# A change to a kernel

A Trainium2 kernel in raw Bass. Each change is traced through the code before it is run; then its result is given, and at the end why.

## The inputs

From the reference program:

~~~python
D_MODEL = 1024
BATCH = 1
SEQ = 256
DEPTH = 1
GRID_W = 64
CTX_LEN = 256
N_HEADS = 6
QK_NOPE_DIM = 128
QK_ROPE_DIM = 64
V_HEAD_DIM = 128
Q_LORA_RANK = 384
KV_LORA_RANK = 256
MLA_WIDTH = N_HEADS * V_HEAD_DIM
FOURIER_GROUPS = 4
FOURIER_GROUP_DIM = 64
FOURIER_WIDTH = FOURIER_GROUPS * FOURIER_GROUP_DIM
MIX_WIDTH = MLA_WIDTH + FOURIER_WIDTH
IN_PROJ_WIDTH = FOURIER_WIDTH + Q_LORA_RANK + KV_LORA_RANK + QK_ROPE_DIM
ROPE_BASE = 10000.0
Q_BLOCK = 128
N_EXPERTS = 32
TOP_K = 4
D_FF = 1024
SWIGLU_LIMIT = 7.0
SWIGLU_ALPHA = 1.702
EXPERT_BLOCK = 128
RMS_EPS = 1e-6
N_MOD = 6
D_A = D_MODEL // 2
GMLP_GROUPS = 4
GMLP_CHUNK = 128
D_B = D_MODEL // 2
CONV_WIDTH = 31
HEAD_DIM = 64
N_HEADS_2 = D_MODEL // 128
D_C = N_HEADS_2 * HEAD_DIM
MOBA_BLOCK = 256
MOBA_TOPK = 3
Q_CHUNK = 128
N_BRANCH = 3
D_BRANCH = 512
W_IN_COLS = 3 * D_A + 3 * D_B + 4 * D_C + N_BRANCH * D_MODEL
ALPHA = (2 * DEPTH) ** 0.25
BETA = (8 * DEPTH) ** -0.25
LN_EPS = 1e-5
DEPTH_3 = 2
N_MOD_3 = 9
def setup_inputs(seed=0):
    out = dict(first_inputs(seed))
    for name, value in second_inputs(seed + 1).items():
        if name != "x":
            out[name + "_2"] = value
    for name, value in third_inputs(seed + 2).items():
        if name != "x":
            out[name + "_3"] = value
    return out
def setup_inputs(seed=0):
    import zlib
    import numpy as np
    out = dict(_drawn_inputs(seed))
    spreads = {}
    factors = {'norm_ffn_post': 2.742,
     'norm_q_lat': 6.343,
     'b_gate': 8.0,
     'b_up': 8.0,
     'b_down': 8.0,
     'mod_b_3': 5.453,
     'norm_g_3': 3.539,
     'pool_scale_3': 6.277,
     'diff_lambda_3': 8.0,
     'diff_subln_g_3': 7.573}
    for name, (base, spread) in spreads.items():
        noise = np.random.default_rng([zlib.crc32(name.encode()), seed]).standard_normal(out[name].shape)
        drawn = base * np.exp(spread * noise) if base else spread * noise
        out[name] = jnp.asarray(drawn.astype(out[name].dtype))
    for name, factor in factors.items():
        out[name] = (out[name] * factor).astype(out[name].dtype)
    return out
~~~

## The kernel

This version passes the check below. Parts that the changes do not touch are left out, as marked.

~~~python
from contextlib import ExitStack, contextmanager
import concourse.bass as bass
import numpy as np
from concourse import mybir
F32 = mybir.dt.float32
F32R = mybir.dt.float32r
I32 = mybir.dt.int32
ALU = mybir.AluOpType
ACT = mybir.ActivationFunctionType
AX = mybir.AxisListType.X
P = 128
D = 1024
SEQ = 256
TT = SEQ // P
# ... lines 15 to 18 left out
H_MLA, NOPE, ROPE, VDIM = 6, 128, 64, 128
# ... lines 20 to 22 left out
E, TOPK, DFF = 32, 4, 1024
# ... lines 24 to 26 left out
ROWS = 4
# ... lines 28 to 32 left out
WINDOWS = (2, 4, 8, 16)
# ... lines 34 to 43 left out
class Signal:
    def __init__(self, nc, name, unit=1):
        self.sem, self.unit = nc.alloc_semaphore(name=name), unit
        self.sent, self.seen, self.turn, self.base = 0, {}, 0, 0
    def up(self):
        self.sent += self.unit
        return self.sem, self.unit
    def own(self, back=0):
        return self.sem, self.turn + (self.sent - back * self.unit)
    def next(self, eng, n=1):
        who = eng.engine
        self.seen[who] = self.seen.get(who, self.base) + n * self.unit
        return self.sem, self.turn + self.seen[who]
# ... lines 57 to 65 left out
        before = [(s.sent, s.seen.get(eng.engine, s.base)) for s, _ in per_turn]
# ... lines 67 to 77 left out
class Core:
    def __init__(self, ctx, nc, ins, out):
        self.nc, self.ins, self.out, self.ctx = nc, ins, out, ctx
# ... lines 81 to 83 left out
        sb = lambda name, shape: ctx.enter_context(nc.sbuf_tensor(name, shape, F32))
        self.stage_signals, self.family_signals = [], {}
        self.x = sb("x", [P, TT, D])
        self.hT = sb("hT", [P, KT, SEQ])
# ... lines 88 to 114 left out
    def column(self, name, at=0, n=1):
        a = self.vec[name] + at
        return self.cols[:, a:a + n]
    def claim(self, pe, b):
        if self.filled[b].sent:
            pe.wait_ge(self.emptied[b].sem, self.filled[b].turn + self.filled[b].sent)
    def read(self, eng, b):
        return self.emptied[b].sem, self.filled[b].turn + self.filled[b].seen[eng.engine]
    def copied(self, pe, *banks):
        for b in banks:
            pe.wait_ge(self.emptied[b].sem, self.filled[b].turn + self.filled[b].sent)
class Stage:
    def __init__(self, core, name, family=None):
        self.core, self.nc, self.name, self.ctx, self.family = core, core.nc, name, ExitStack(), family
# ... lines 129 to 135 left out
    def sb(self, name, shape, dtype=F32):
        return self.ctx.enter_context(self.nc.sbuf_tensor(f"{self.name}_{name}", shape, dtype))
    def sem(self, name, unit=1):
        if self.family is not None and name in self.core.family_signals:
            signal = self.core.family_signals[name]
            signal.base, signal.seen = signal.sent, {}
            return signal
        signal = Signal(self.nc, f"{self.name}_{name}", unit)
        if self.family is not None:
            self.core.family_signals[name] = signal
        self.core.stage_signals.append(signal)
        return signal
# ... lines 148 to 151 left out
class RowTiles:
    def __init__(self, core, st, groups, home):
        self.core, self.tiles = core, []
# ... lines 155 to 160 left out
        for tile, landed, rows, _, group, a in self.tiles:
# ... lines 162 to 169 left out
    def tensor(self, pe, b, first, end):
        at = self.tiles[first][3]
        for tile, landed, rows, column, group, _ in self.tiles[first:end]:
# ... lines 173 to 180 left out
        self.core, self.nc, self.ins = core, core.nc, core.ins
# ... lines 182 to 195 left out
        nc, core = self.nc, self.core
# ... lines 197 to 225 left out
class SideSums:
    def __init__(self, st, w, first, n_pieces, acc, n_turns, slot=None, bias=None):
        self.st, self.rows, self.acc, self.first = st, KT // 2, acc, first
        self.per_turn = n_pieces // n_turns
        self.n_pieces, self.before, self.n_turns = n_pieces, n_pieces % n_turns, n_turns
# ... lines 231 to 241 left out
        self.turn = [(x, self.per_turn) for x in self.loads + self.w_used] + [(self.step, (2 * KT - 2) * self.per_turn)]
    def gpsimd(self, pool, ready=None):
        def load(s, cols):
            self.st.nc.gpsimd.dma_start(self.slot[s][:], self.w[:, s * self.rows:(s + 1) * self.rows, cols])\
                .then_inc(*self.w_in[s].up())
# ... lines 247 to 278 left out
class Norm:
    def __init__(self, st, x, hT, scale=None, shift=None, tag="", normalise=False, xn=None,
                 squared=False):
        self.st, self.x, self.hT, self.scale, self.shift = st, x, hT, scale, shift
        self.normalise, self.squared = normalise or scale is not None, squared
# ... lines 284 to 307 left out
        nc, core = self.st.nc, self.st.core
# ... lines 309 to 342 left out
        nc, core = self.st.nc, self.st.core
# ... lines 344 to 356 left out
    def tensor(self, pe, wait=True):
        nc, core = self.st.nc, self.st.core
# ... lines 359 to 374 left out
class RmsResidual:
    def __init__(self, st, banks, row, y, junk):
        self.st, self.banks, self.row, self.y, self.junk = st, banks, row, y, junk
        self.small = st.sb("post_small", [P, 4, TT])
        self.sq = st.sb("post_sq", [P, TT, 2])
        self.squared, self.total, self.root, self.inv, self.added = [st.sem(f"post_{n}") for n in (
            "squared", "total", "root", "inv", "added")]
    def parts(self):
# ... lines 383 to 385 left out
    def scalar(self, act):
        core, run = self.st.core, self.st.nc.scalar.activation
        core.load_root(act)
        for t, n, b, o in self.parts():
            act.wait_ge(*core.filled[b].next(act))
            run(self.junk[:, t, o], core.bank[b][:], ACT.Square, accum_out=self.sq[:, t, n:n + 1])\
                .then_inc(*self.squared.up())
# ... lines 393 to 397 left out
    def vector(self, dve):
        core, vec, small = self.st.core, self.st.nc.vector, self.small
        for t, n, b, o in self.parts():
            dve.wait_ge(*core.filled[b].next(dve))
            if n == 0:
                dve.wait_ge(*self.squared.next(dve, 2))
# ... lines 404 to 418 left out
def mla(core):
    nc, ins = core.nc, core.ins
    tab = ins["tables"]
    with Stage(core, "mla") as st:
# ... lines 423 to 481 left out
        with Stage(core, "mla_norm") as s0:
# ... lines 483 to 489 left out
            def _(sp):
# ... lines 491 to 495 left out
                for which in range(2):
                    sp.dma_start(brows[which:P:32, :], ins["b_mod"][0:4, :]).then_inc(*brows_in.up())
# ... lines 498 to 563 left out
        with Stage(core, "mla_heads") as s1:
# ... lines 565 to 585 left out
            post = RmsResidual(s1, (3, 4, 5, 6), apost, hidden, ctx_x)
# ... lines 587 to 602 left out
            at = {}
# ... lines 604 to 610 left out
            def free(what):
                return core.emptied[at[what][0]].up()
            def taken(eng, *whats):
                for what in whats:
                    b, n = at[what]
# ... lines 616 to 618 left out
            def _(pe):
                bank = core.bank
                for half in range(2):
                    pe.wait_ge(*w_in_in[half].next(pe))
                    for t in range(TT):
                        for n in range(2):
# ... lines 625 to 627 left out
                            for k in range(4 * half, 4 * half + 4):
                                last = nc.tensor.matmul(bank[b][:, 0:448], core.hT[:, k, t * P:(t + 1) * P],
# ... lines 630 to 646 left out
                for k in range(KT):
                    for s, src in enumerate((core.hT, ctx_hT)):
# ... lines 649 to 723 left out
                def turn(p):
                    taken(pe, ("rope", p))
                    core.claim(pe, 2)
                    fill(nc.tensor.matmul(bank[2][:, SEQ:], table("turn1"), rot[:, 0, :], start=True, stop=True),
                         2, ("turned", p))
# ... lines 729 to 736 left out
                def scores(p):
# ... lines 738 to 741 left out
                    for t in range(TT):
                        mine = slice(t * P, (t + 1) * P)
# ... lines 744 to 747 left out
                        for i in range(2):
                            b, rows = 3 + 2 * i + t, slice(i * ROPE, (i + 1) * ROPE)
# ... lines 750 to 796 left out
                turn(0)
# ... lines 798 to 807 left out
                turn(1)
# ... lines 809 to 814 left out
                turn(2)
# ... lines 816 to 822 left out
                early, late = (0, 1, 2, 3, 6, 7), (4, 5)
                out(0, early)
                values(2)
                out(1, early)
# ... lines 827 to 829 left out
                out(2, early + late)
                out(3, early + late)
# ... lines 832 to 834 left out
            def _(sp):
# ... lines 836 to 853 left out
                sp.dma_start(apost, ins["norm_attn_post"].partition_broadcast(P)).then_inc(*gain_in.up())
# ... lines 855 to 859 left out
                for m in range(2):
                    core.experts_w.load(sp, 0, m)
            @block.vector
            def _(dve):
# ... lines 864 to 892 left out
                for b in (5, 7):
                    src = ready(dve, ("ctx", b))
                    for h in range(2):
                        j = 2 * (b - 4) + h
                        op = vec.tensor_scalar(ctx_hT[:, j, :], src[:, h * SEQ:(h + 1) * SEQ], core.mod1[:, 3, j:j + 1],
                                               core.mod1[:, 2, j:j + 1], ALU.mult, ALU.add)
# ... lines 899 to 986 left out
                vec.tensor_copy(core.mod1[:, 4, :], src[:, 0:KT])
                vec.scalar_tensor_tensor(core.mod1[:, 5, :], src[:, KT:2 * KT], 1.0, pre["norm_ffn_pre"],
# ... lines 989 to 996 left out
                post.vector(dve)
            @block.scalar
            def _(act):
# ... lines 1000 to 1018 left out
                for t in range(TT):
                    src = ready(act, ("px", t, 1))
                    run(px[:, t, 448:], src[:, 0:448], ACT.Copy).then_inc(*free(("px", t, 1)))
                    if t == 0:
                        for b in (4, 6):
                            src = ready(act, ("ctx", b))
                            for h in range(2):
                                j = 2 * (b - 4) + h
                                op = run(ctx_hT[:, j, :], src[:, h * SEQ:(h + 1) * SEQ], ACT.Identity,
                                         scale=core.mod1[:, 3, j:j + 1], bias=core.mod1[:, 2, j:j + 1])
# ... lines 1029 to 1054 left out
                def exponents(p):
                    for i, t in BLOCKS:
                        n = (2 * p + i) * TT + t
                        act.wait_ge(*top.next(act))
                        run(prob[i][:, t, :], core.bank[at["scores", p, i, t][0]][:], ACT.Exp, bias=soft[:, 1, n:n + 1],
# ... lines 1060 to 1084 left out
                take_turned(2)
                for b in (3, 4, 5, 6):
                    core.filled[b].catch_up(act, 1)
                post.scalar(act)
class FirstItem:
    def __init__(self, st):
        self.h_rows = st.sb("h_rows", [P, TT, D])
# ... lines 1092 to 1099 stand in the diff
    return slice(first, first + (P - 1) * ROWS + 1, ROWS)
def route(core, item, gatesT, info, first_slot, expert_of, weights_of, n_items, ends_of, weights):
    nc, ins = core.nc, core.ins
    N = ITEMS + 1
    with Stage(core, "route") as st:
        wr, br = st.sb("wr", [P, KT, E]), st.sb("br", [P, E])
# ... lines 1106 to 1112 stand in the diff
        top8 = st.sb("top8", [P, TT, 8])
        some, need, neg_top, total, inv = [st.sb(n, [P, TT]) for n in ("some", "need", "neg_top", "total", "inv")]
        rounds, ends, past = [st.sb(n, [P, E]) for n in ("rounds", "ends", "past")]
        over_by = st.sb("over_by", [P, E, 4])
        column = st.sb("column", [P, 3])
        diagonal = st.sb("diagonal", [P, 2, N])
        owner = st.sb("owner", [P, N])
        step, topped, exped, gated, masked, chosen, listed = [st.sem(n) for n in (
            "step", "topped", "exped", "gated", "masked", "chosen", "listed")]
        logits_copied, x_copied, xs_done = st.sem("logits_copied"), st.sem("x_copied"), st.sem("xs_done")
        by_expert = lambda a: a.rearrange("p t e -> p e t")
        block = st.block()
        @block.sync
        def _(sp):
            table = lambda name, n: ins["tables"][:, AT[name]:AT[name] + n]
            sp.dma_start(wr[:], ins["w_router"].rearrange("(k p) n -> p k n", p=P)).then_inc(*w_in.up())
            sp.dma_start(br[:], ins["b_router"].partition_broadcast(P)).then_inc(*b_in.up())
# ... lines 1130 to 1140 stand in the diff
            norm.tensor(pe, wait=False)
            pe.wait_ge(*w_in.next(pe))
            core.claim(pe, 4)
            for k in range(KT):
                if k % 2 == 0:
                    core.copied(pe, k // 2)
                last = nc.tensor.matmul(bank[4][0:E, 0:SEQ], wr[:, k, :], core.hT[:, k, :],
# ... lines 1148 to 1150 left out
            pe.wait_ge(*logits_copied.next(pe))
# ... lines 1152 to 1155 left out
            for t in range(TT):
                for n in range(2):
                    b = 2 * t + n
                    core.claim(pe, b)
                    for j in range(4):
                        last = nc.tensor.transpose(bank[b][:, j * P:(j + 1) * P],
                                                   core.hT[:, 4 * n + j, t * P:(t + 1) * P], core.ident[:])
# ... lines 1163 to 1179 left out
            for t in range(TT):
                for n in range(2):
                    last = nc.tensor.matmul(bank[7][n * SLOTS:(n + 1) * SLOTS, :], item.choice[:, t, :],
                                            item.h_rows[:, t, n * 512:(n + 1) * 512], start=t == 0, stop=t == TT - 1)
# ... lines 1184 to 1190 left out
            for j in range(4):
                last = nc.tensor.transpose(bank[7][:, j * P:(j + 1) * P], item.x_rows[:, adjacent(j)], core.ident[:])
# ... lines 1193 to 1196 left out
        def _(act):
            run = nc.scalar.activation
            norm.scalar(act)
            def take(n):
                for b in (2 * n, 2 * n + 1):
                    act.wait_ge(*core.filled[b].next(act))
                    run(item.h_rows[:, n, b % 2 * 512:(b % 2 + 1) * 512], core.bank[b][:], ACT.Copy)\
# ... lines 1204 to 1214 left out
            run(item.x_rows[:], core.bank[7][:], ACT.Copy).then_inc(*core.emptied[7].up())
            act.wait_ge(*core.emptied[7].own())
            act.sem_inc(x_copied.up()[0], 1)
            act.wait_ge(*core.filled[7].next(act))
            run(item.xs[:], core.bank[7][:], ACT.Copy).then_inc(*core.emptied[7].up())
        @block.vector
        def _(dve):
# ... lines 1222 to 1227 left out
            norm.vector(dve)
# ... lines 1229 to 1232 left out
            dve.sem_inc(logits_copied.up()[0], 1)
# ... lines 1234 to 1269 left out
            for t in range(TT):
                op = vec.tensor_scalar(item.choice[:, t, :], item.slot_no[:, 0:SLOTS], info[:, 0, t:t + 1], None,
# ... lines 1272 to 1293 left out
            vec.tensor_scalar(owner[:], core.bank[4][:, 0:N], E - 1.0, None, ALU.min).then_inc(*core.emptied[4].up())
            dve.wait_ge(*core.read(dve, 4))
            vec.tensor_copy(weights_of[:], owner[:]).then_inc(*step.up())
class ExpertWeights:
    def __init__(self, st):
        self.nc, self.ins, self.parts = st.nc, st.core.ins, KT // ROWS
        self.all = st.sb("raw", [P, 3 * self.parts * ROWS * D])
# ... lines 1301 to 1308 stand in the diff
        self.nc.sync.dma_start(to, source.rearrange("o (p k) n -> p (o k) n", p=P)).then_inc(landed, 16)
    def load(self, sp, which, m, free=None):
        for q in range(self.parts):
            p = self.parts * m + q
# ... lines 1313 to 1323 stand in the diff
    PIECES = 3 * PARTS
    raw, landed = weights.raw, weights.landed
# ... lines 1326 to 1332 stand in the diff
        residual_of_y = RmsResidual(st, range(4), post, y, h_rows)
        post_ready = st.sem("post_ready")
        cur = st.sb("cur", [P, 2 * KT + 3 * TT + 2])
        LEAST = E
        items = nc.values_load(n_items[0:1, 0:1], min_val=LEAST, max_val=ITEMS)
        sem = lambda n: st.sem(n).sem
        used = [sem(f"used{i}") for i in range(PIECES)]
        g_copied, u_copied, y_copied = [sem(f"{n}_copied") for n in "guy"]
        g_turned, u_turned = sem("g_turned"), sem("u_turned")
# ... lines 1342 to 1349 left out
        G, U, Y, X = 4, 5, 6, 7
        turned = lambda b: core.bank[b][:].rearrange("p (j h s) -> p j h s", h=2, s=SLOTS)
        tiles = lambda a: a[:].rearrange("p (j h s) -> p j h s", h=2, s=SLOTS)
        def after(eng, semaphore, count):
            if not (isinstance(count, int) and count <= 0):
                eng.wait_ge(semaphore, count)
        def number(eng):
            return eng.value_load(n_items[0:1, 0:1], min_val=LEAST, max_val=ITEMS)
        def expert_at(eng, e):
            at = weights_of[0:1, e:e + 1] if isinstance(e, int) else weights_of[0:1, bass.ds(e, 1)]
            return eng.value_load(at, min_val=0, max_val=E - 1)
        def ended(eng, e):
            at = ends_of[0:1, e:e + 1] if isinstance(e, int) else ends_of[0:1, bass.ds(e, 1)]
# ... lines 1363 to 1404 stand in the diff
                        kt = ROWS * q + k
                        for h in range(2):
                            last = nc.tensor.matmul(bank[b][h * HALF:(h + 1) * HALF, :], stationary(kt),
                                                    raw[p][:, k, h * C:(h + 1) * C], start=kt == 0, stop=kt == KT - 1)
                    last.then_inc(used[p], 1)
            def gate(e, expert, q):
                product(expert, 0, G, lambda kt: tiles(xs)[:, kt % 4, kt // 4, :], [q])
            def up(e, expert):
                after(pe, u_taken, e)
                product(expert, 1, U, lambda kt: tiles(xs)[:, kt % 4, kt // 4, :])
            def down(expert, q):
                product(expert, 2, Y, lambda kt: tiles(act_s)[:, kt % 4, kt // 4, :], [q])
            def turn(count, rows, copied, b, done):
                after(pe, copied, count)
                for j in range(4):
                    last = nc.tensor.transpose(bank[b][:, j * P:(j + 1) * P], rows[:, adjacent(j)], core.ident[:])
                last.then_inc(done, 1)
            def gather(e):
                after(pe, choice_ready, e)
                after(pe, xs_ready, e - 1)
                for t in range(TT):
                    for n in range(2):
                        last = nc.tensor.matmul(bank[X][n * HALF:(n + 1) * HALF, :], choice[:, t, :],
                                                h_rows[:, t, n * C:(n + 1) * C], start=t == 0, stop=t == TT - 1)
# ... lines 1429 to 1435 left out
            def scatter(e, end=False):
                after(pe, spread_ready, e + 1)
                after(pe, y_copied, e + 1)
                for t in range(TT):
                    for h in range(2):
                        rows = slice(h * HALF, (h + 1) * HALF)
                        op = nc.tensor.matmul(bank[2 * t + h][:], spread[rows, t * P:(t + 1) * P], ys[rows, :],
                                              start=False, stop=end)
                        if end:
                            op.then_inc(*core.filled[2 * t + h].up())
            after(pe, xs_ready, 0)
            first = expert_at(pe, 0)
            for q in range(PARTS):
                gate(0, first, q)
            gather(1)
            up(0, first)
            turn(1, g_rows, g_copied, G, g_turned)
            turn(1, x_rows, x_copied, X, x_turned)
            turn(1, u_rows, u_copied, U, u_turned)
            pe.wait_ge(*item.bias_in.next(pe))
            for t in range(TT):
                for h in range(2):
                    core.claim(pe, 2 * t + h)
                    nc.tensor.matmul(bank[2 * t + h][:], gatesT[:, t * P:(t + 1) * P], bd[:, h * C:(h + 1) * C],
                                     start=True, stop=False)
            with pe.Fori(1, items) as e:
                after(pe, xs_ready, e)
                after(pe, g_taken, e)
                expert = expert_at(pe, e)
                for q in range(PARTS):
                    gate(e, expert, q)
# ... lines 1467 to 1471 left out
                turn(e + 1, g_rows, g_copied, G, g_turned)
                spreading(e - 1, Y, y_copied, e)
                up(e, expert)
                turn(e + 1, x_rows, x_copied, X, x_turned)
                turn(e + 1, u_rows, u_copied, U, u_turned)
# ... lines 1477 to 1481 left out
            for q in range(PARTS):
# ... lines 1483 to 1486 left out
        def _(act):
# ... lines 1488 to 1494 left out
            def take_y(e):
                after(act, used[PIECES - 1], e + 1)
                run(ys[:], bank[Y][:], ACT.Copy).then_inc(y_copied, 1)
            def take_g(e):
                after(act, used[PARTS - 1], e + 1)
                run(g_rows[:], bank[G][:], ACT.Copy).then_inc(g_copied, 1)
            def take_u(e):
                take_rows(e + 1)
                after(act, used[2 * PARTS - 1], e + 1)
                run(u_rows[:], bank[U][:], ACT.Copy).then_inc(u_copied, 1)
# ... lines 1505 to 1509 left out
            with act.Fori(1, items) as e:
# ... lines 1511 to 1517 left out
        def _(dve):
            bank, vec = core.bank, nc.vector
            def choose(e, at):
                after(dve, gathered, e - 1)
                for t in range(TT):
                    op = vec.tensor_scalar(choice[:, t, :], slot_no[:, 0:SLOTS], at[:, t:t + 1], None, ALU.is_equal)
# ... lines 1524 to 1527 left out
            bias = lambda name, mine: core.cols[:, bass.ds(mine * KT + core.vec[name], KT)]
            def owner(e, more=0):
                at = slice(e + more, e + more + 1) if isinstance(e, int) else bass.ds(e + more, 1)
                return dve.value_load(expert_of[0:1, at], min_val=0, max_val=E - 1 + more)
# ... lines 1532 to 1535 left out
            def expert(e, first):
# ... lines 1537 to 1542 left out
                vec.tensor_copy(cur[:, RANK:NEXT], row(info[:, bass.ds(mine, 1), :])).then_inc(own, 1)
                vec.tensor_copy(cur[:, NEXT:START], row(info[:, bass.ds(following, 1), 0:TT])).then_inc(own, 1)
                vec.tensor_copy(cur[:, START:], first_slot[:, e:e + 2] if first else first_slot[:, bass.ds(e, 2)])\
# ... lines 1546 to 1558 left out
                after(dve, g_turned, e + 1)
                vec.tensor_tensor(tiles(gate), turned(G), wide(cur[:, 0:KT]), ALU.add).then_inc(g_taken, 1)
# ... lines 1561 to 1572 left out
            expert(0, True)
            with dve.Fori(1, items) as e:
                expert(e, False)
            dve.wait_ge(*item.post_in.next(dve))
            vec.tensor_tensor(post[:], post[:], core.gate1[:, 1, :], ALU.mult).then_inc(*post_ready.up())
# ... lines 1578 to 1580 left out
def experts(core):
    nc, ins = core.nc, core.ins
    with Stage(core, "experts") as st:
        gatesT = st.sb("gatesT", [E, SEQ])
        y = core.hT[:].rearrange("p k n -> p (k n)").rearrange("p (t n) -> p t n", t=TT)
        info = st.sb("info", [P, E + 1, 2 * TT])
        first_slot = st.sb("first_slot", [P, ITEMS + 1])
        expert_of, weights_of = [st.sb(n, [P, ITEMS + 1], I32) for n in ("expert_of", "weights_of")]
        n_items = st.sb("n_items", [P, 1], I32)
        ends_of = st.sb("ends_of", [P, E], I32)
# ... lines 1591 to 1596 stand in the diff
def second(core):
    nc, ins = core.nc, core.ins
    tab = ins["tables"]
    with Stage(core, "second") as st:
        pT = core.big
        A_U, A_V, A_G, B_VAL, B_GLU, B_G, C_Q, C_K, C_V, C_G, MERGE = range(0, 44, 4)
        tiles = lambda a, n=4: pT[:, a:a + n, :]
# ... lines 1604 to 1607 left out
        ring = core.ring
        w_k = [ring[:, s, :].rearrange("p (k n) -> p k n", k=KT) for s in range(2)]
        w_out = [ring[:, s, :].rearrange("p (k n) -> p k n", k=4) for s in range(2)]
# ... lines 1611 to 1629 left out
        mixedT = core.hT
        slot_in = core.slot_in
        consts_in, branch_in, out_in, ln_in = [st.landed(n) for n in ("consts_in", "branch_in", "out_in", "ln_in")]
        norm = Norm(st, core.x, core.hT)
        S = {n: st.sem(n) for n in ("padded", "sig_glu", "conv", "silu_a", "silu_b", "silu_c", "var", "dev",
                                       "av_ready", "step", "z_ready", "neg_top", "exped", "prob_ready",
                                       "centred", "squared", "chan_var", "chan_dev", "scaled", "cv_ready", "yb_ready",
# ... lines 1637 to 1642 left out
        def _(sp):
            sp.dma_start(brow, ins["mod_b_3_row"][2 * D:3 * D].partition_broadcast(P)).then_inc(*brow_in.up())
            sp.dma_start(sg[:], ins["sg_w_2"].rearrange("g t s -> t g s")).then_inc(*consts_in.up())
            for i, name in enumerate(("v_ln_g_2", "v_ln_b_2", "sg_b_2")):
                sp.dma_start(rows[:, i, :], ins[name].partition_broadcast(P)).then_inc(*consts_in.up())
# ... lines 1648 to 1651 left out
            with turns(sp, W2 // 1024 - 1, (slot_in[0], 1), (slot_in[1], 1), (core.filled[1], 1),
                       (core.filled[3], 1)) as i:
                for s in range(2):
                    sp.wait_ge(*core.filled[1 + 2 * s].next(sp))
                    sp.dma_start(w_k[s], w_in[:, :, bass.ds(i * 1024 + (1024 + s * 512), 512)])\
# ... lines 1657 to 1667 left out
            for i, name in enumerate(("ln_g_2", "ln_b_2")):
                sp.dma_start(ln_rows[:, i, :], ins[name].partition_broadcast(P)).then_inc(*ln_in.up())
# ... lines 1670 to 1672 left out
        def _(pe):
            bank = core.bank
            norm.tensor(pe)
            def project(count, between=lambda b: None):
                with turns(pe, count, (slot_in[0], 1), (slot_in[1], 1), *[(core.filled[b], 1) for b in range(4)]):
                    for s in range(2):
                        pe.wait_ge(*slot_in[s].next(pe))
                        for q in range(2):
                            b = 2 * s + q
                            core.claim(pe, b)
                            for f in (2 * q, 2 * q + 1):
                                for k in range(KT):
                                    last = nc.tensor.matmul(bank[b][:, (f % 2) * SEQ:(f % 2 + 1) * SEQ],
                                                            w_k[s][:, k, f * P:(f + 1) * P], core.hT[:, k, :],
# ... lines 1687 to 1756 left out
            pe.wait_ge(*S["squared"].next(pe))
# ... lines 1758 to 1810 left out
        def _(act):
            bank, run = core.bank, nc.scalar.activation
            norm.scalar(act)
            def take(first, count, func):
                with turns(act, count, *[(core.filled[b], 1) for b in range(4)],
                           *[(core.emptied[b], 1) for b in range(4)]) as i:
                    for b in range(4):
                        act.wait_ge(*core.filled[b].next(act))
                        run(pT[:, bass.ds(i * 8 + (first + 2 * b), 2), :],
# ... lines 1820 to 1839 left out
            run(glu[:, :, 0:SEQ], tiles(B_GLU), ACT.Square).then_inc(*S["squared"].up())
# ... lines 1841 to 1860 left out
        def _(dve):
# ... lines 1862 to 1871 left out
            norm.vector(dve)
# ... lines 1873 to 2002 left out
            for t in range(TT):
                for n in range(2):
                    b, o = 2 * t + n, slice(n * 512, (n + 1) * 512)
# ... lines 2006 to 2013 left out
                for n in range(2):
                    o = slice(n * 512, (n + 1) * 512)
# ... lines 2016 to 2019 left out
class FfnWeights:
# ... lines 2021 to 2023 left out
        self.ins = core.ins
# ... lines 2025 to 2030 left out
    def slots(layer, which):
        return (0, 1) if which == 0 else (1, 0)
    def load_gu(self, sp, layer, which, s, at):
        w_gu = self.ins["ffn_w_gu_3"][layer, which].rearrange("(k p) n -> p k n", p=P)
        for m in range(2):
            sp.dma_start(self.wgu[:, s, m], w_gu[:, :, at(m * DFF3)]).then_inc(*self.gu_in[s].up())
    def load_wd(self, sp, layer, which, s, at):
        sp.dma_start(self.wd[:, s], self.ins["ffn_w_down_3"][layer, which][at(0), :]
                     .rearrange("(f p) n -> p f n", p=P)).then_inc(*self.wd_in[s].up())
    def step(self, n):
        return lambda o: slice(o + n * self.F, o + (n + 1) * self.F)
    def first_steps(self, sp, layer, which):
        for n, s in enumerate(self.slots(layer, which)):
            self.load_gu(sp, layer, which, s, self.step(n))
            self.load_wd(sp, layer, which, s, self.step(n))
class Seven:
    ORDER = ("p1", "p2", "p4", "p5", "p6", "p7", "p3")
    HALF = KT // 2
    def __init__(self, st, hT, turned, sums):
        self.st, self.nc, self.hT, self.t, self.s = st, st.nc, hT, turned, sums
        self.t_ready, self.summed, self.p1_ready = [st.sem(n) for n in ("t_ready", "summed", "p1_ready")]
        self.step = st.sem("seven_step")
    def vector_tokens(self, dve):
        core, half = self.st.core, self.HALF
        for b in range(4):
            dve.wait_ge(*core.emptied[b].ahead(1))
        b11, b12 = self.hT[:, 0:half, 0:P], self.hT[:, 0:half, P:]
        b21, b22 = self.hT[:, half:, 0:P], self.hT[:, half:, P:]
# ... lines 2059 to 2076 left out
    def tensor(self, pe, w, first):
        core, half, t, s, hT = self.st.core, self.HALF, self.t, self.s, self.hT
# ... lines 2079 to 2105 left out
        core = self.st.core
# ... lines 2107 to 2110 left out
        core, vec, step = self.st.core, self.nc.vector, self.step
# ... lines 2112 to 2134 left out
def ffn(core, layer, which, scale, shift, gate, beside=None, following=None, early=None, finish=()):
    nc, ins = core.nc, core.ins
    F = FfnWeights.F
    steps = DFF3 // F
    weights = core.ffn_weights
    wgu, wd, gu_in, wd_in = weights.wgu, weights.wd, weights.gu_in, weights.wd_in
    A, B = weights.slots(layer, which)
    with Stage(core, f"ffn{layer}{which}", "ffn") as st:
# ... lines 2143 to 2145 left out
        norm = Norm(st, core.x, core.hT, scale, shift,
                    xn=weights.spare[:, 0:TT * D].rearrange("p (t n) -> p t n", t=TT), squared=True)
# ... lines 2148 to 2163 left out
        def _(pool):
            if pool_row is not None:
                (gate_row, own), = [(g, o) for _, _, g, o in finish if o is not None]
                nc.gpsimd.dma_start(pool_row[:], own.partition_broadcast(P)).then_inc(*pool_row_in.up())
# ... lines 2168 to 2174 left out
        def _(sp):
            if early:
                early(sp)
            def load(s, at, to=(layer, which), down_used=None):
                sp.wait_ge(*core.filled[7].next(sp))
                weights.load_gu(sp, *to, s, at)
                sp.wait_ge(*(down_used or wd_used.next(sp)))
                weights.load_wd(sp, *to, s, at)
# ... lines 2183 to 2191 left out
        def _(pe):
            bank = core.bank
            norm.tensor(pe, wait=False)
            def up(s, first=False):
                pe.wait_ge(*gu_in[s].next(pe, 2))
                seven.tensor(pe, wgu[:, s], first)
# ... lines 2198 to 2258 left out
        def _(act):
# ... lines 2260 to 2276 left out
            for i, (part, _, gate_row, own) in enumerate(finish):
# ... lines 2278 to 2281 left out
                for h in range(2):
# ... lines 2283 to 2285 left out
                    if own is not None:
                        act.wait_ge(*core.read(act, b_of(n)))
                        act.sem_inc(raw_gate.up()[0], 1)
# ... lines 2289 to 2292 left out
        def _(dve):
# ... lines 2294 to 2324 left out
            for part, to, *_ in finish:
# ... lines 2326 to 2329 left out
                vec.tensor_copy(by_half(core.mod3[:, to, 2 * part, :]), columns[:, 0, 0]).then_inc(*step.up())
# ... lines 2331 to 2335 left out
class SevenDown:
    STRASSEN = 9
    BANK = {"p1": 0, "p2": 1, "p3": 2, "p4": 3, "p5": 4, "p6": 5, "p7": 6}
    OUT = (7, 0, 1, 5)
    def __init__(self, st, act, slots, landed, of_act, of_weights, scratch):
        self.st, self.nc, self.act, self.slots, self.landed = st, st.nc, act, slots, landed
        self.s, self.t, self.scratch = of_act, of_weights, scratch
        self.combined, self.used = st.sem("down_combined"), st.sem("down_used")
        self.p1_copied, self.step = st.sem("down_p1_copied"), st.sem("down_step")
        self.steps = act.shape[1]
    def parts(self, n):
# ... lines 2347 to 2349 left out
    def combine(self, dve, n):
# ... lines 2351 to 2356 left out
        if n >= 2:
            dve.wait_ge(*self.used.next(dve))
# ... lines 2359 to 2367 left out
    def tensor(self, pe, n):
        core, bank = self.st.core, self.st.core.bank
# ... lines 2370 to 2372 left out
        for name, left, right in (("p1", a(0, 0), b(0, 0)), ("p2", a(1, 0), b(1, 0)), ("p6", s[1], t[1]),
# ... lines 2374 to 2376 left out
            at = self.BANK[name]
# ... lines 2378 to 2380 left out
            if n == self.STRASSEN - 1:
                last.then_inc(*core.filled[at].up())
        if n < self.STRASSEN - 1:
            last.then_inc(*self.used.up())
    def tensor_rest(self, pe):
        core = self.st.core
# ... lines 2387 to 2389 left out
        for i, at in enumerate(self.OUT):
# ... lines 2391 to 2397 left out
            last.then_inc(*core.filled[at].up())
    def scalar(self, act):
        core = self.st.core
# ... lines 2401 to 2404 left out
        core, vec = self.st.core, self.nc.vector
# ... lines 2406 to 2438 left out
def ffn_late(core, layer, which, scale, shift, gate, early):
    nc, ins = core.nc, core.ins
    F = FfnWeights.F
    steps = DFF3 // F
    weights = core.ffn_weights
    wgu, wd, gu_in = weights.wgu, weights.wd, weights.gu_in
    A, B = weights.slots(layer, which)
    with Stage(core, f"ffn{layer}{which}", "ffn") as st:
# ... lines 2447 to 2449 left out
        ring = core.ring[:].rearrange("p s n -> p (s n)")
        u = ring[:, 4096:4096 + 6 * P].rearrange("p (i m n) -> p i m n", i=3, m=2)
        of_act = ring[:, 4864:4864 + 8 * P].rearrange("p (s i n) -> p s i n", s=2, i=4)
        norm = Norm(st, core.x, core.hT, scale, shift,
                    xn=weights.spare[:, 0:TT * D].rearrange("p (t n) -> p t n", t=TT), squared=True)
# ... lines 2455 to 2469 left out
        def _(sp):
# ... lines 2471 to 2488 left out
            for n in (7, 8, 9):
                sp.wait_ge(*down.used.next(sp))
                load_down(n)
        @block.tensor
        def _(pe):
            norm.tensor(pe, wait=False)
            def up(s, first=False):
                pe.wait_ge(*gu_in[s].next(pe, 2))
                seven.tensor(pe, wgu[:, s], first)
# ... lines 2498 to 2569 left out
def residual(core, dve, gate, junk, added, banks=range(4)):
# ... lines 2571 to 2578 left out
class PoolTables:
    def __init__(self, core, st):
        self.core, self.ins = core, core.ins
        G = len(WINDOWS)
        self.means, self.means_in = st.sb("pool_means", [P, TT, G, SEQ]), st.landed("means_in")
    def load(self, sp):
        G = len(WINDOWS)
        sp.dma_start(self.means[:], self.ins["tables"][:, AT["means"]:AT["means"] + TT * G * SEQ]
                     .rearrange("p (t g n) -> p t g n", t=TT, g=G)).then_inc(*self.means_in.up())
def pool_mixer(core, tables_of_pool, scale, shift, gate):
    nc, ins = core.nc, core.ins
    G = len(WINDOWS)
    with Stage(core, "pool") as st:
# ... lines 2592 to 2595 left out
        norm = Norm(st, core.x, dT, scale, shift, squared=True)
# ... lines 2597 to 2610 left out
        def _(pe):
# ... lines 2612 to 2614 left out
            pe.wait_ge(*norm.normed.next(pe, TT))
# ... lines 2616 to 2654 left out
def diff_attention(core, first_qk, qk_in, scale, shift, gate):
    nc, ins = core.nc, core.ins
    SC = DH3 ** -0.5
    with Stage(core, "diff") as st:
        wv = core.big[:].rearrange("p a b -> p (a b)")[:, 0:8192].rearrange("p (k n) -> p k n", k=KT)
        ring = core.ring[:].rearrange("p s n -> p (s n)")
# ... lines 2661 to 2666 left out
        turn = st.sb("turn", [P, P])
# ... lines 2668 to 2675 left out
        norm = Norm(st, core.x, core.hT, scale, shift, xn=ring[:, 5120:7168].rearrange("p (t n) -> p t n", t=TT),
                    squared=True)
# ... lines 2678 to 2680 left out
        S = {n: st.sem(n) for n in ("turned", "lam_sum", "lam_exp", "neg_top", "prob_ready", "o_taken", "o_sq",
                                       "o_mean", "o_root", "o_ready", "step", "added", "exped")}
# ... lines 2683 to 2689 left out
        def _(sp):
            for i, name in enumerate(("cos3", "sin3")):
                sp.dma_start(cs[:, i, :], ins["tables"][:, AT[name]:AT[name] + SEQ]).then_inc(*small_in.up())
            sp.dma_start(turn[:], ins["tables"][:, AT["turn3"]:AT["turn3"] + P]).then_inc(*small_in.up())
# ... lines 2694 to 2703 left out
        def _(pe):
            bank = core.bank
            norm.tensor(pe, wait=False)
# ... lines 2707 to 2891 left out
        def _(dve):
# ... lines 2893 to 2932 left out
            def take_o(h):
# ... lines 2934 to 2940 left out
                dve.sem_inc(S["o_taken"].up()[0], 1)
# ... lines 2942 to 3015 left out
def third(core):
    w = core.ins["mod_w_3"]
    with Stage(core, "third") as st:
# ... lines 3019 to 3021 left out
        with Stage(core, "pool_tables") as s1:
            tables_of_pool = PoolTables(core, s1)
            with Stage(core, "layer0") as s0:
                sums = s0.sb("sums", [P, 6 * PIECE])
                ffn(core, 0, 0, *part(0, 0), (w[0], 3, 6, sums, b_row(0)), following=(0, 1),
                    early=tables_of_pool.load,
# ... lines 3028 to 3045 left out
        def load_gain(sp):
            sp.dma_start(gain[:], core.ins["final_g_3"].partition_broadcast(P)).then_inc(*gain_in.up())
# ... lines 3048 to 3059 left out
    nc, ins = core.nc, core.ins
    with Stage(core, "first") as st:
        core.mod1, core.gate1 = st.sb("mod1", [P, 6, KT]), st.sb("gate1", [P, 2, D])
        core.cpad = st.sb("cpad", [P, KT, 32])
        core.experts_w = ExpertWeights(st)
# ... lines 3065 to 3068 left out
        core = Core(ctx, nc, ins, out)
# ... lines 3070 to 3079 left out
def tables():
# ... lines 3081 to 3089 left out
    turn = np.zeros((ROPE, ROPE))
# ... lines 3091 to 3105 left out
    first, last = [np.stack([np.clip(n + o * w // 2, 0, SEQ) for w in WINDOWS]) for o in (-1, 1)]
# ... lines 3107 to 3113 left out
    c64, s64, turn = np.ones((DH3, SEQ)), np.zeros((DH3, SEQ)), np.zeros((DH3, DH3))
# ... lines 3115 to 3145 left out
    arrays, ins = {}, {}
# ... lines 3147 to 3163 left out
~~~

## The check

Each version is built for the chip and then run in the instruction-level simulator with its race detector on. The run must end, and the outputs must be finite and agree with the reference within bounds. A version can fail by a data race, a semaphore race, a deadlock, NaN or inf, wrong values, a read of memory that it has not written, or a refusal by the build. The simulator fills memory that was never written with NaN and refuses most reads of bytes that still belong to an earlier tile.

## Change 1, to the kernel above

~~~diff
--- before.py
+++ after.py
@@ -1092,8 +1092,8 @@
         self.choice = st.sb("choice", [P, TT, SLOTS])
         self.x_rows, self.xs = st.sb("x_rows", [P, 512]), st.sb("xs", [P, KT * SLOTS])
         self.slot_no = st.sb("slot_no", [P, 2 * SLOTS])
-        self.bd = st.sb("bd", [E, D])
         self.post = st.sb("post", [P, D])
+        self.bd = self.post[0:E, :]
         self.bias_in, self.post_in = st.landed("bias_in"), st.landed("post_in")
 def adjacent(j):
     first = j // ROWS * ROWS * P + j % ROWS
@@ -1106,7 +1106,8 @@
         upper, row = st.sb("upper", [P, P]), st.sb("row", [P, 5])
         row_no, over = row[:, 0:1], row[:, 1:5]
         w_in, b_in, small_in = st.landed("w_in"), st.landed("b_in"), st.landed("small_in")
-        norm = Norm(st, core.x, core.hT, core.mod1[:, 5, :], core.mod1[:, 4, :], squared=True)
+        norm = Norm(st, core.x, core.hT, core.mod1[:, 5, :], core.mod1[:, 4, :], squared=True,
+                    xn=weights.early[:, 0:TT * D].rearrange("p (t n) -> p t n", t=TT))
         logitT = st.sb("logitT", [E, SEQ])
         logit, above, equal, rank, mask, expo, slot, gates = [st.sb(n, [P, TT, E]) for n in (
             "logit", "above", "equal", "rank", "mask", "expo", "slot", "gates")]
@@ -1130,11 +1131,12 @@
             sp.dma_start(upper[:], table("upper", P)).then_inc(*small_in.up())
             sp.dma_start(item.slot_no[:], table("slot", 2 * SLOTS)).then_inc(*small_in.up())
             sp.dma_start(row[:], table("row", 5)).then_inc(*small_in.up())
-            sp.dma_start(item.bd[:], ins["b_down"]).then_inc(*item.bias_in.up())
+            sp.dma_start(item.bd, ins["b_down"]).then_inc(*item.bias_in.up())
             weights.load(sp, 0, 2)
-            for q in range(weights.parts):
-                weights.stage_gate(sp, 1, q)
-            sp.dma_start(item.post[:], ins["norm_ffn_post"].partition_broadcast(P)).then_inc(*item.post_in.up())
+            for p in range(weights.parts):
+                weights.stage(sp, 1, p)
+            sp.wait_ge(*logits_copied.next(sp))
+            weights.stage(sp, 1, weights.parts)
         @block.tensor
         def _(pe):
             bank = core.bank
@@ -1301,8 +1303,8 @@
         self.raw = [self.all[:, i * ROWS * D:(i + 1) * ROWS * D].rearrange("p (k n) -> p k n", n=D)
                     for i in range(3 * self.parts)]
         self.landed = [st.sem(f"landed{i}").sem for i in range(3 * self.parts)]
-        self.staged = [st.sem(f"gate_staged{q}").sem for q in range(self.parts)]
-        self.home = [st.sem(f"gate_home{q}").sem for q in range(self.parts)]
+        self.staged = [st.sem(f"staged{p}").sem for p in range(self.parts + 1)]
+        self.home = [st.sem(f"home{p}").sem for p in range(self.parts + 1)]
     def load_part(self, sp, which, m, q, to, landed):
         which = which if not isinstance(which, int) else slice(which, which + 1)
         source = self.ins[("w_gate", "w_up", "w_down")[m]][which, ROWS * q * P:ROWS * (q + 1) * P, :]
@@ -1313,11 +1315,13 @@
             if free is not None:
                 free(p)
             self.load_part(sp, which, m, q, self.raw[p][:], self.landed[p])
-    def stage_gate(self, sp, which, q):
-        to = self.ring[:, q, :].rearrange("p (k n) -> p k n", n=D)
-        self.load_part(sp, which, 0, q, to, self.staged[q])
-    def bring_home(self, pool, q):
-        return self.nc.gpsimd.tensor_copy(self.raw[q].rearrange("p k n -> p (k n)"), self.ring[:, q, :])
+    def room(self, p):
+        return self.ring[:, p, :] if p < self.parts else self.early[:]
+    def stage(self, sp, which, p):
+        to = self.room(p).rearrange("p (k n) -> p k n", n=D)
+        self.load_part(sp, which, p // self.parts, p % self.parts, to, self.staged[p])
+    def bring_home(self, pool, p):
+        return self.nc.gpsimd.tensor_copy(self.raw[p].rearrange("p k n -> p (k n)"), self.room(p))
 def experts_tiled(core, item, y, gatesT, info, first_slot, expert_of, weights_of, n_items, ends_of, weights):
     nc, ins = core.nc, core.ins
     PARTS, C, HALF = KT // ROWS, 512, 64
@@ -1326,7 +1330,8 @@
     with Stage(core, "tiled") as st:
         h_rows, choice, x_rows, xs, slot_no, bd, post = (item.h_rows, item.choice, item.x_rows, item.xs, item.slot_no,
                                                           item.bd, item.post)
-        g_rows, u_rows, ys = [st.sb(n, [P, C]) for n in ("g_rows", "u_rows", "ys")]
+        g_rows, ys = [st.sb(n, [P, C]) for n in ("g_rows", "ys")]
+        u_rows = g_rows
         gate, up, sig, act_s = [st.sb(n, [P, KT * SLOTS]) for n in ("gate", "up", "sig", "act_s")]
         gated = st.sb("gated", [P, TT, 2 * SLOTS])
         spread = st.sb("spread", [P, SEQ])
@@ -1363,42 +1368,50 @@
             return eng.value_load(at, min_val=1, max_val=ITEMS)
         @block.sync
         def _(sp):
-            def load(e, m):
+            def at(e):
+                return slice(e, e + 1) if isinstance(e, int) else bass.ds(e, 1)
+            def load(e, last, p):
+                sp.wait_ge(used[p], last)
+                weights.load_part(sp, at(e), p // PARTS, p % PARTS, raw[p][:], landed[p])
+            def stage(e, p):
+                sp.wait_ge(weights.home[p], e)
+                weights.stage(sp, at(e), p)
+            with sp.Fori(1, E - 1) as e:
                 last = ended(sp, e - 1)
-                which = slice(e, e + 1) if isinstance(e, int) else bass.ds(e, 1)
-                weights.load(sp, which, m, lambda p: sp.wait_ge(used[p], last))
-            with sp.Fori(1, E - 1) as e:
-                load(e, 1)
-                for q in range(PARTS):
-                    sp.wait_ge(weights.home[q], e + 1)
-                    weights.stage_gate(sp, bass.ds(e + 1, 1), q)
-                load(e, 2)
-            for m in (1, 2):
-                load(E - 1, m)
-            for q in range(PARTS):
-                sp.wait_ge(weights.home[q], E)
+                load(e, last, PARTS + 1)
+                for p in range(PARTS):
+                    stage(e + 1, p)
+                for p in range(2 * PARTS, PIECES):
+                    load(e, last, p)
+                stage(e + 1, PARTS)
+            sp.dma_start(post[:], ins["norm_ffn_post"].partition_broadcast(P)).then_inc(*item.post_in.up())
+            last = ended(sp, E - 2)
+            for p in range(PARTS + 1, PIECES):
+                load(E - 1, last, p)
+            for p in range(PARTS):
+                sp.wait_ge(weights.home[p], E)
             core.first_w_in_2(sp)
-        room = [sem(f"gate_room{q}") for q in range(PARTS)]
+        room = [sem(f"room{p}") for p in range(PARTS + 1)]
         @block.gpsimd
         def _(pool):
-            for q in range(PARTS):
-                pool.wait_ge(landed[q], 16)
-                pool.sem_inc(weights.home[q], 1)
+            for p in range(PARTS + 1):
+                pool.wait_ge(landed[p], 16)
+                pool.sem_inc(weights.home[p], 1)
             with pool.Fori(1, E) as e:
                 last = ended(pool, e - 1)
-                for q in range(PARTS):
-                    pool.wait_ge(weights.staged[q], 16 * e)
-                    pool.wait_ge(used[q], last)
-                    pool.sem_inc(room[q], 1)
-                    weights.bring_home(pool, q).then_inc(weights.home[q], 1)
+                for p in range(PARTS + 1):
+                    pool.wait_ge(weights.staged[p], 16 * e)
+                    pool.wait_ge(used[p], last)
+                    pool.sem_inc(room[p], 1)
+                    weights.bring_home(pool, p).then_inc(weights.home[p], 1)
         @block.tensor
         def _(pe):
             bank = core.bank
             def product(expert, m, b, stationary, parts=range(PARTS)):
                 for q in parts:
                     p = PARTS * m + q
-                    if m == 0:
-                        pe.wait_ge(weights.home[q], expert + 1)
+                    if p <= PARTS:
+                        pe.wait_ge(weights.home[p], expert + 1)
                     else:
                         pe.wait_ge(landed[p], 16 * expert + 16)
                     for k in range(ROWS):
@@ -1591,6 +1604,7 @@
         weights = core.experts_w
         item = FirstItem(st)
         core.ring = weights.ring = core.hold("ring", [P, 2, 4096])
+        weights.early = st.sb("early", [P, ROWS * D])
         route(core, item, gatesT, info, first_slot, expert_of, weights_of, n_items, ends_of, weights)
         core.slot_in = [Signal(nc, f"slot_in{s}", 16) for s in range(2)]
         experts_tiled(core, item, y, gatesT, info, first_slot, expert_of, weights_of, n_items, ends_of, weights)
~~~

### Trace

1. The diff, hunk by hunk.
 - FirstItem: `bd` becomes `self.post[0:E, :]`, partitions 0-31 of `post`.
 - route: Norm's `xn` becomes the first 2048 columns of `weights.early`.
 - route sync: `post` is no longer loaded. Parts 0 and 1 of expert 1 are staged, then part 2 after a wait on `logits_copied`.
 - ExpertWeights: `staged` and `home` grow to three semaphores. `room(p)`, `stage` and `bring_home` cover part 2, which is the first half of w_up.
 - tiled: `u_rows = g_rows`.
 - tiled sync, gpsimd and tensor: part 2 goes through `early`; the `post` load moves here; `home[2]` replaces `landed[2]` in `product`.
 - experts: `early` is allocated, [P, 4096] fp32.

2. Shapes. `parts = KT // ROWS` = 2 and PIECES = 6. For p = 2, `p // self.parts` = 1 and `p % self.parts` = 0: w_up, rows 0-511, going to `raw[2]`. `early[:]` rearranges to k = 4, n = 1024. Both operands of `gpsimd.tensor_copy` are 4096 fp32 in SBUF, so GpSimd may touch them. `xn` takes 2 x 1024 = 2048 columns. `bd[:, h*C:(h+1)*C]` is a [32, 512] slice from partition 0, the same contraction rows as `gatesT`. These are legal.

3. Space. `early` adds 16 KiB. In route, 4 KiB of `bd` goes and Norm's own xn (8 KiB if it was separate) is no longer needed. In tiled, 4 KiB of `bd` and 2 KiB of `u_rows` go, for a growth of 10 KiB. The total cannot be formed, because many allocations are left out.

4. Is `xn` still read when part 2 lands in `early`? The stage follows `sp.wait_ge(*logits_copied.next(sp))`, value 1. The tensor engine runs `norm.tensor`, then the logits matmuls into bank 4, with `core.copied(pe, k // 2)` for banks 0 to 3 before every second k. DVE's `dve.sem_inc(logits_copied.up()[0], 1)` follows its handling of bank 4. The exact wait lies in lines 1229 to 1232, left out, but the PE already relies on the same signal. The transposes out of `xn` precede the logits in PE order. Every SP load that PE needs is issued before the new wait, so it cannot block itself. This closes on the printed chain.

5. Does `post` overwrite `bd` while it is read? PE waits `bias_in` and reads `bd` before `pe.Fori(1, items)`. SP starts the `post` DMA after its loop e = 1..30. The last trip waits `used[3] >= ended(29)`, and at least one item for each expert gives a count well above 1. `used[3]` reaches 2 only with item 1's up matmuls, after the `bd` matmuls in PE order. The Trainium skill (TensorE) states that MATMULs start and complete in program order. DVE waits `post_in` at 16 before reading `post`, and there is one DMA of 16. This closes.

6. Counts for part 2. Expert 0: `landed[2]` = 16, pool raises `home[2]` to 1, and `product` waits expert + 1 = 1. Expert 1: route's stage gives `staged[2]` = 16, and pool e = 1 waits 16 and `used[2] >= ended(0)`, copies, and `home[2]` = 2. SP trip e = 1 ends with `stage(2, 2)`, waiting `home[2] >= 2`, so `early` is free. Middle, e = 15: `stage(16, 2)` waits 16, reached by the copy of expert 15. Last trip e = 30 stages expert 31; `staged[2]` = 496 = 16 * 31 and pool's last trip e = 31 waits 496. Parts 3, 4 and 5 are loaded for e = 1..30 in the loop and for 31 after it, giving 512 = 16 * 31 + 16. All counts agree.

7. Can SP, pool and PE form a cycle? Trip e of SP waits in turn: `used[3]` for expert e-1, `home[0..1] >= e+1`, `used[4..5]` for e-1, `home[2] >= e+1`. The copies of expert e need only stages issued in trip e-1 and uses by expert e-1. The down of the last item of e-1 may run after the gate of the first item of e. That gate needs `home[0..1] = e+1`, from stages of trip e-1, and no later load. The up of the first item of e needs `home[2] = e+1`, staged at the end of trip e-1, and `landed[3]` for e, issued first in trip e. No wait points forward. At the end `first_w_in_2` writes the ring after `home[0..1] >= 32`; `early` is not in the ring. This closes.

8. Does the `g_rows` alias hold within the loop? The PE order is gate(e), ..., `turn(e + 1, g_rows, ...)`, `up(e, expert)`, ..., `turn(e + 1, u_rows, ...)`. ScalarE's `take_u(e)` waits `after(act, used[2 * PARTS - 1], e + 1)`, that is `used[3]`, raised by up(e) after the g transposes. So in the loop the overwrite follows the read. The next `take_g(e+1)` waits `used[1] >= e+2`, raised by gate(e+1), which follows the u transposes. Both directions close for e >= 1.

9. Does it hold before the loop? There the PE order differs: gate(0), `gather(1)`, `up(0, first)`, and only then `turn(1, g_rows, g_copied, G, g_turned)`. `used[3]` reaches 1 at the end of up(0), before the transposes that read `g_rows`. `take_g(0)` writes `g_rows` once `used[1] >= 1`. `take_u(0)` runs `take_rows(1)`, for the gather issued before up(0), then waits `used[3] >= 1` and writes `run(u_rows[:], bank[U][:], ACT.Copy)`, now the same bytes. Nothing printed in `take_u` waits for `g_turned`. PE's turn waits `g_copied >= 1`, which orders it after `take_g(0)` only.

10. Could something else order them? A sigmoid on ScalarE between `take_g(0)` and `take_u(0)` would wait through `g_turned` and DVE's gate add, and would close the gap. The prologue calls are in lines 1505 to 1509, left out. With separate buffers no such wait was needed. On the printed lines the transposes of `g_rows` and the copy of u into it both become ready at the end of up(0), with no edge between them. Either the detector reports it, or item 0's gate is taken from up values.

11. Weighing. The staging of part 2, the `post` and `bd` overlay and the `xn` overlay close. The weak place is item 0: `used[3] >= 1` does not cover the read of `g_rows`, although the same wait does so for every later item. It would be met at the first item as an unordered write against a PE read in SBUF. The unseen ScalarE prologue is the one thing that could save it, so a data race is forecast with moderate confidence.

Verdict before the run: it fails with a data race (chance of passing: 39 in 100).

### Result

The version failed with a data race.

~~~text
RaceCondition: Single-core race (core 0)
WRITE(tiled_g_rows) without proper synchronization with prior op READ(tiled_g_rows) which is PE instruction #523, but this WRITE is only synchronized with PE instructions through #522.
Prior Instruction I-1712 :  PE Matmult wait:S[tiled_g_copied]>=1 out=[dt.float32@bank4_set:[[512, 128], [1, 128]]] in=[dt.float32@ident_set:[[128, 128], [1, 128]], dt.float32@tiled_g_rows_set:[[512, 128], [4, 128]]] start_tensor_calc=True stop_tensor_calc=True is_transpose=True tile_size=(128, 128) tile_position=(0, 0) 
Current Instruction I-1967 : ACT Activation wait:S[tiled_used3]>=1 out=[dt.float32@tiled_g_rows_set:[[512, 128], [1, 512]]] in=[dt.float32@bank5_set:[[512, 128], [1, 512]], 0, 1, 0] func=ActivationFunctionType.Copy  update:S[tiled_u_copied]++1
~~~

## Trying a fix

Step 9 found it: PE #523 is the first prologue transpose reading `tiled_g_rows`; I-1967 is ACT's u copy. Its `tiled_used3` >= 1 covers PE through #522, the end of `up(0, first)`. Transposing before that product makes the same wait cover the read, as in the loop.

~~~diff
--- before.py
+++ after.py
@@ -1462,6 +1462,6 @@
                 gate(0, first, q)
             gather(1)
+            turn(1, g_rows, g_copied, G, g_turned)
             up(0, first)
-            turn(1, g_rows, g_copied, G, g_turned)
             turn(1, x_rows, x_copied, X, x_turned)
             turn(1, u_rows, u_copied, U, u_turned)
~~~

The g transposes now precede the matmul that raises `used[3]`, so `take_u(0)` writes after their read. They wait `g_copied` >= 1, which needs gate(0) only, so a deadlock is likely only if the left-out ScalarE prologue takes u before g. No count or space total changes. `take_g(1)` still follows the u transposes through `used[1]`. A later fault hidden by this stop remains possible, but the other printed chains close. Chance of passing: 86 in 100.

The patched version passed the check.

The run confirms that moving the four g transposes ahead of `up(0, first)` cures the race, and no second fault showed; the patched version was not run on a chip. The patch keeps every part of the change. It gives up one overlap: PE now waits for `g_copied` before the prologue's up product. The forecast's deadlock condition guessed at ScalarE's left-out prologue. The loop already has this order, so no other printed place needs mending.

## Why change 1 failed

The deciding rule comes from the code and the message: a wait on `used[3]` covers only PE work issued up to its increment. Before the change `u_rows` was a tensor of its own, so no order between this write and the g transposes was needed. The Trainium skill (Trainium Architecture — The Big Picture) calls unsynchronised concurrent access to the same memory a real hazard, so the result on a chip could be wrong too: item 0's gate could take up values (not run).

The trace in hindsight. The forecast was right. Step 9 decided it, and step 8 showed why the loop is safe. Step 10 left open whether ScalarE's left-out prologue held a wait that orders the two; the message settles that it does not. Step 3 left the space total open, and the version was built and run, so space was no obstacle. Step 4 leaned on the left-out DVE wait before `logits_copied`, and step 8 on a loop body partly left out. The patched version keeps the overlays and the part 2 staging of steps 4 to 7 and passes with them, though only together, so no run tested one of them alone.

To carry over. When two buffers of a pipeline are merged into one, check the prologue's issue order separately from the loop's: there too, the write must be ordered after the last read of the old contents.
